# A change to a kernel

A Trainium2 kernel in raw Bass. Each change is traced through the code before it is run; then its result is given, and at the end why.

## The inputs

From the reference program:

~~~python
D_MODEL = 1024
BATCH = 1
SEQ = 256
DEPTH = 2
NSA_HEADS = 8
NSA_GROUPS = 2
NSA_HPG = NSA_HEADS // NSA_GROUPS
NSA_DK = 64
NSA_DV = 64
CMP_BLOCK = 32
CMP_STRIDE = 16
SLC_BLOCK = 64
N_SELECT = 16
WINDOW = 512
MLA_HEADS = 8
MLA_NOPE = 64
MLA_ROPE = 32
MLA_V = 64
MLA_Q_RANK = 384
MLA_KV_RANK = 256
ROPE_THETA = 10000.0
D_FF = 2816
N_MOD = 9
Q_BLOCK = 128
NORM_EPS = 1e-6
IN_SPLITS = (
    NSA_HEADS * NSA_DK,
    NSA_GROUPS * NSA_DK,
    NSA_GROUPS * NSA_DV,
    NSA_GROUPS * NSA_DK,
    NSA_GROUPS * NSA_DV,
    NSA_GROUPS * NSA_DK,
    NSA_GROUPS * NSA_DV,
    3 * NSA_HEADS,
    MLA_Q_RANK,
    MLA_KV_RANK,
    MLA_ROPE,
    2 * D_MODEL,
)
IN_TOTAL = sum(IN_SPLITS)
N_MIXERS = 2
N_A_LAYERS = (DEPTH + 1) // 2
N_B_LAYERS = DEPTH // 2
RMS_EPS = 1e-6
LRU_WIDTH = D_MODEL
LRU_HEADS = 4
LRU_BLOCK = LRU_WIDTH // LRU_HEADS
CONV_WIDTH = 4
LRU_C = 8.0
RWKV_HEAD = 64
RWKV_HEADS = D_MODEL // RWKV_HEAD
DECAY_LORA = 64
AAA_LORA = 64
GATE_LORA = 128
def setup_inputs(seed=0):
    out = dict(first_inputs(seed))
    for name, value in second_inputs(seed + 1).items():
        if name != "x":
            out[name + "_2"] = value
    return out
def setup_inputs(seed=0):
    import zlib
    import numpy as np
    out = dict(_drawn_inputs(seed))
    spreads = {}
    factors = {'cmpk_pe': 3.374,
     'mla_q_norm': 8.0,
     'mla_kv_norm': 5.332,
     'a_conv_b_2': 2.81,
     'a_gate_b_2': 8.0,
     'b_w1_2': 8.0,
     'b_w2_2': 8.0,
     'b_a0_2': 2.907,
     'b_a1_2': 2.999,
     'b_a2_2': 3.08,
     'b_gn_b_2': 33.685,
     'a_b_in_2': 3.126,
     'b_gn_g_2': 2.667}
    for name, (base, spread) in spreads.items():
        noise = np.random.default_rng([zlib.crc32(name.encode()), seed]).standard_normal(out[name].shape)
        drawn = base * np.exp(spread * noise) if base else spread * noise
        out[name] = __import__('jax').numpy.asarray(drawn.astype(out[name].dtype))
    for name, factor in factors.items():
        out[name] = (out[name] * factor).astype(out[name].dtype)
    return out
~~~

## The kernel

This version passes the check below. Parts that the changes do not touch are left out, as marked.

~~~python
import numpy as np
import concourse.bass as bass
from concourse import mybir
from contextlib import ExitStack
F32 = mybir.dt.float32
F32R = mybir.dt.float32r
BF16 = mybir.dt.bfloat16
ALU = mybir.AluOpType
ACT = mybir.ActivationFunctionType
AX = mybir.AxisListType
D = 1024
S = 256
# ... lines 13 to 22 left out
ADA_FIRST, ADA_BOOT = 16, 4
NBLOCKS = 640
OFF_Q, OFF_KC, OFF_VC, OFF_KS, OFF_VS, OFF_KW, OFF_VW, OFF_G, OFF_CQ, OFF_CKV, OFF_KR, OFF_GM = (
    0, 512, 640, 768, 896, 1024, 1152, 1280, 1304, 1688, 1944, 1976)
SMALL_COLS = [
    ("b_ada", 2 * 72), ("mla_q_norm", 2 * 3), ("mla_kv_norm", 2 * 2), ("final_norm", 8),
    ("ln_gains", 2 * 6 * 8), ("mem_norm", 8), ("conv_w", 4 * 8), ("conv_b", 8), ("b_in", 16),
    ("gate_b", 16), ("lambda", 8), ("b_out", 8), ("mu", 6 * 8), ("w0", 8), ("a0", 8), ("k_k", 8),
    ("k_a", 8), ("r_k", 8), ("gn_g", 8), ("gn_b", 8), ("pe", 4 * 16), ("cw2", 4 * 64),
# ... lines 32 to 38 stand in the diff
    for n, w in cols:
        out[n] = (at, w)
        at += w
    return out, at
CONST, NCONST = offsets(CONST_COLS)
CONST1, NCONST1 = offsets(CONST1_COLS)
CONST2, NCONST2 = offsets(CONST2_COLS)
CONSTB, NCONSTB = offsets(CONSTB_COLS)
SMALL, NSMALL = offsets(SMALL_COLS)
# ... lines 48 to 62 left out
class Lane:
# ... lines 64 to 67 left out
    def wait(self, *toks):
        for c, v in flat(toks):
            if self.seen.get(id(c), 0) < v:
                self.seen[id(c)] = v
                self.code.append(lambda e, c=c, v=v: e.wait_ge(c.sem, v))
    def op(self, fn, *toks):
        self.wait(*toks)
        self.code.append(lambda e: fn(e).then_inc(self.count.sem, 1))
        return self.count.up()
    def dma(self, out, in_, done, *toks):
        self.wait(*toks)
        self.code.append(lambda e: e.dma_start(out, in_).then_inc(done.sem, 16))
        return done.up(16)
    def last(self):
        return (self.count, self.count.n)
# ... lines 83 to 85 left out
class Ring:
    def __init__(self, bufs, free=None):
        self.bufs = bufs
        self.free = [free] * len(bufs)
        self.i = -1
    def next(self):
        self.i = (self.i + 1) % len(self.bufs)
        return self.i, self.bufs[self.i], self.free[self.i]
def trunk_program(nc, wst, smalls, consts, consts1, consts2, constsb, x_t, mem_t, c_rows, ada_w, cmp_w, out_t, last=99):
# ... lines 95 to 99 left out
    pe, act, dve, pool, sp = (Lane(count(n)) for n in ("pe", "act", "dve", "pool", "sp"))
    def everyone():
        return [pe.last(), act.last(), dve.last(), pool.last()]
    def mm(out, lhsT, rhs, start, stop, *toks):
        return pe.op(lambda e: e.matmul(out, lhsT, rhs, start=start, stop=stop, skip_group_check=True), *toks)
    def turn(out, in_, *toks, rows=0, lower=False):
        k = in_.shape[0]
        idn = ident[rows:rows + k, rows:rows + k]
        if lower:
            return mm(out, in_, idn, True, True, *toks)
        return pe.op(lambda e: e.transpose(out, in_, idn), *toks)
    def fn(out, in_, func, *toks, bias=None, scale=None, accum=None):
        kw = {}
        if bias is not None:
            kw["bias"] = bias
        if scale is not None:
            kw["scale"] = scale
        if accum is not None:
            kw["accum_out"] = accum
        return act.op(lambda e: e.activation(out, in_, func, **kw), *toks)
    def copy(out, in_, *toks, scale=None):
        return fn(out, in_, ACT.Copy, *toks, scale=scale)
    def vcopy(out, in_, *toks):
        return dve.op(lambda e: e.tensor_copy(out, in_), *toks)
    def tt(out, a, b, op, *toks):
        return dve.op(lambda e: e.tensor_tensor(out, a, b, op), *toks)
    def ts(out, a, s1, op0, *toks, s2=None, op1=None):
        if op1 is None:
            return dve.op(lambda e: e.tensor_scalar(out, a, s1, None, op0), *toks)
        return dve.op(lambda e: e.tensor_scalar(out, a, s1, s2, op0, op1), *toks)
    def stt(out, a, s, b, op0, op1, *toks, accum=None):
        if accum is not None:
            return dve.op(lambda e: e.scalar_tensor_tensor(out, a, s, b, op0, op1, accum_out=accum), *toks)
        return dve.op(lambda e: e.scalar_tensor_tensor(out, a, s, b, op0, op1), *toks)
    def zero(out, *toks, value=0.0):
        return pool.op(lambda e: e.memset(out, value), *toks)
    MUL, ADD, SUB, MAX = ALU.mult, ALU.add, ALU.subtract, ALU.max
    small = sb("small", [128, NSMALL])
    const = sb("const", [128, NCONST])
    X = sb("X", [128, KT, S])
    Uh, Ul = sb("Uh", [128, KT, S + 2], F32R), sb("Ul", [128, KT, S + 2], F32R)
    Vh, Vl = sb("Vh", [128, KT, S + 2], F32R), sb("Vl", [128, KT, S + 2], F32R)
# ... lines 142 to 149 left out
    eps = sb("eps", [128, 2])
    PS = ctx.enter_context(nc.psum_tensor("PS", [128, 8, 512], F32))
    bfree = [None] * 8
    def sm(name, j, n=1):
        at, w = SMALL[name]
        return small[:, at + j:at + j + n]
# ... lines 156 to 158 left out
    keep, kept = [count(f"keep{l}") for l in range(L)], [nc.dram_tensor(f"kept{l}", (128, 2, KT * S), F32).ap() for l in range(L)]
# ... lines 160 to 163 left out
    at = {"block": -1, "col": BW, "high": 0, "low": 0, "load": 0, "lead": SPLIT_SLOTS}
    loaded, high, split, used = {}, {}, {}, {}
# ... lines 166 to 188 left out
    def weight(key, width=128):
        if at["col"] + width > BW:
            if at["block"] >= 0:
                used[at["block"]] = pe.last()
            at["block"] += 1
            at["col"] = 0
            order.append([])
            split_low(at["block"] + max(at["lead"] - 1, 1))
            split_high(at["block"] + at["lead"])
            split_low(at["block"] + 1)
        b, c = at["block"], at["col"]
        order[b].append((key, c, width))
        at["col"] += width
        s = b % SPLIT_SLOTS
        return whi[:, s, c:c + width], wlo[:, s, c:c + width], split[b]
    def mm3(out, w, xh, xl, start, stop, *toks):
        mm(out, w[0], xh, start, False, w[2], *toks)
        mm(out, w[0], xl, False, False)
        return mm(out, w[1], xh, False, stop)
# ... lines 208 to 211 left out
    def project(b, name, lead, m, xh, xl, nk, xt, half=0):
# ... lines 213 to 216 left out
    def project_steps(tiles, lead, xh, xl, xt, n=S):
# ... lines 218 to 242 left out
        bfree[b] = d
# ... lines 244 to 246 left out
    t3 = Ring([T3[:, i, :] for i in range(3)])
    sq = Ring([SQ[:, i, :] for i in range(KT)])
    def normed(rb, tok, mul, add, xh, xl, free, src=None, st=None):
        src = X if src is None else src
# ... lines 251 to 260 left out
        for k in range(KT):
            i, t, fr = t3.next()
# ... lines 263 to 273 left out
    class Scaled:
# ... lines 275 to 277 left out
        def add(self, k, t):
            self.pend.append((k, fn(self.xh[:, k, 0:S], X[:, k, :], ACT.Identity, t, self.toks, scale=self.mul(k))))
# ... lines 280 to 283 left out
    class Squares:
# ... lines 285 to 290 left out
        def add(self, ap, t, bias=None):
            i, buf, fr = sq.next()
            if bias is None:
                s = fn(buf, ap, ACT.Square, t, fr)
            else:
                s = fn(buf, ap, ACT.Square, t, fr, bias=bias)
            self.held.append((i, buf, s))
            return s
# ... lines 299 to 312 left out
        def done(self, keep=1):
# ... lines 314 to 326 left out
        for ready in steps:
# ... lines 328 to 330 left out
    one = ExitStack()
# ... lines 332 to 340 left out
        at, w = CONST1[name]
        return const1[:, at:at + w]
    def cb(name):
        at, w = CONSTB[name]
# ... lines 345 to 356 left out
    def ada_load():
        i = ada_at["load"]
        if i < 2 * 72:
            slots, done = (ada0, ada_first) if i < ADA_FIRST else (ada, ada_done)
# ... lines 361 to 374 left out
    def modulation(l, g, plus=None, times=None):
        if (l, g) not in mod_ready:
# ... lines 377 to 380 left out
            cols = mod[:, c0:c0 + 8]
# ... lines 382 to 388 left out
    def shift_columns(l, g, xh, xl, free=None):
        _, t = modulation(l, g)
        src = mod[:, l * 72 + g * 8:l * 72 + g * 8 + 8].unsqueeze(2).broadcast_to((128, KT, 2))
        a = copy(xh[:, :, S:S + 2], src, t, free)
        return tt(xl[:, :, S:S + 2], src, xh[:, :, S:S + 2].bitcast(F32), SUB, a)
    def mem_norm(Mx, t_mx, Mh, Ml, b, free, tokens, keep=1):
# ... lines 395 to 407 left out
        for k in range(KT):
            i, x, fr = t3.next()
# ... lines 410 to 415 left out
    def mem_keys(l, KM, VM, Mh, Ml, mt, banks, free, first=()):
        ready = {}
# ... lines 418 to 452 left out
    def swiglu(l, w, xh, xl, ut, t_sh, squares_, g_mod, ahead, fence, beside=None):
# ... lines 454 to 462 left out
        rows = slice(0, S + 2)
# ... lines 464 to 491 left out
        def lower():
# ... lines 493 to 509 left out
        tiles = [(2 * c + h, 0, f"ffn{w}_{name}", c) for c in range(2) for h, name in enumerate(("gate", "up"))]
# ... lines 511 to 540 left out
    def token_mix(l, vt, t_sh, squares_, ahead, fence):
        ph = ExitStack()
        def pb(name, shape, dt=F32):
            return sb(f"{name}_{l}", shape, dt, ph)
# ... lines 545 to 555 left out
        Pb = PP[:, 0:2048].rearrange("p (h c) -> p h c", h=4)
# ... lines 557 to 563 left out
        BK = sgf[:, 3076:4036].rearrange("p (v i g n) -> p v i g n", v=2, i=16, g=2)
# ... lines 565 to 581 left out
        def rooted(b, scale=1.0):
# ... lines 583 to 633 left out
        bfree[2] = t_kz
# ... lines 635 to 645 left out
        bfree[4] = t_rot
# ... lines 647 to 682 left out
        def pairs(ap):
            return ap.rearrange("p (v g n) -> p v g n", v=2, g=2)[:, :, :, 0:15]
        hsrc = PS[0:64, 6, 0:64].rearrange("p (v x) -> p v x", v=2)[:, :, 0:30].rearrange("p v (g n) -> p v g n", g=2)
        a = copy(pairs(ga), hsrc, p, t_z)
        bfree[6] = a
# ... lines 688 to 791 left out
        def sparse_scores(i):
# ... lines 793 to 807 left out
            pv, pc = [P3[s + g].rearrange("p (n c) -> p n c", n=2) for g in range(2)], PC3[:, i % 3, :]
# ... lines 809 to 814 left out
            for g in range(2):
# ... lines 816 to 818 left out
                for r in range(2):
                    e = fn(pv[g][:, 0:n, r * 128:r * 128 + 128], PS[:, b:b + n, r * 128:r * 128 + 128], ACT.Exp, mx[g],
                           bias=st[:, 0, g, 1 + r:2 + r], accum=st[:, 1, g, 1 + r:2 + r])
# ... lines 822 to 835 left out
        def sparse_values(i):
# ... lines 837 to 840 left out
            for g in range(2):
                pv = P3[s + g].rearrange("p (n c) -> p n c", n=2)
# ... lines 843 to 974 left out
    def scaled(l, g, xh, xl, free=None):
# ... lines 976 to 1003 left out
    two = ExitStack()
# ... lines 1005 to 1008 left out
    LWh, LWl = sb("LWh", [128, 2, S], F32R, two), sb("LWl", [128, 2, S], F32R, two)
# ... lines 1010 to 1012 left out
    def post_tile(m, ps, p, parts, bias=None, scale=None):
# ... lines 1014 to 1074 left out
    def rglru(l, ut, squares_, fence):
        ph = ExitStack()
        def pb(name, shape, dt=F32):
            return sb(name, shape, dt, ph)
# ... lines 1079 to 1085 left out
        def branch_y(m, b, p):
            i, t, fr = t3.next()
# ... lines 1088 to 1120 left out
        def gated(m):
# ... lines 1122 to 1126 left out
            R, I = RI[:, m % 2, 0, :], RI[:, m % 2, 1, :]
# ... lines 1128 to 1190 left out
    def cross(l, ut, squares_, fence):
# ... lines 1192 to 1221 left out
        def values(h):
# ... lines 1223 to 1237 left out
            src = PS[:, o, :].rearrange("p (m s) -> p m s", m=2)
# ... lines 1239 to 1266 left out
    def mlp(l, ut, squares_, fence):
# ... lines 1268 to 1279 left out
        def hidden(c, p):
# ... lines 1281 to 1286 left out
            htok[c] = tt(Hl[:, hs, :, :], h, Hh[:, hs, :, :].bitcast(F32), SUB, d, q)
            rfree[c % 2] = htok[c]
        parts = Squares()
        def down(c):
            hs, n = c % NH, UPT // 2
            for m in range(KT):
                b, half = 2 + m // 2, m % 2
                for kk in range(2):
                    p = mm3(PS[:, b, half * S:half * S + S], weight(("m_w_down", (l,), 2 * c + kk, m)), Hh[:, hs, kk, :],
# ... lines 1296 to 1302 left out
        for k, p in enumerate(project_steps([(c, half, "m_w_up", 2 * c + half) for c in range(2) for half in range(2)], (l,), Vh, Vl, ut)):
# ... lines 1304 to 1315 left out
        u_free[0] = pe.last()
        ph.close()
        return parts
    def rwkv(l, squares_, fence):
        row = (slice(0, 64), slice(64, 128))
        XX = SQ
        R, V = G3[0], G3[1]
        first = ExitStack()
        Bh, Bl = sb("Bh", [128, KT, S], F32R, first), sb("Bl", [128, KT, S], F32R, first)
        ph = ExitStack()
        def pb(name, shape, dt=F32):
            return sb(name, shape, dt, ph)
        def flat2(x):
            return x.rearrange("p a s -> p (a s)")
# ... lines 1330 to 1348 stand in the diff
        d = ts(c_a, sm("a0", 0, 8), -1.0, MUL, fence)
        t_cols = [ts(c_k, sm("k_a", 0, 8), -1.0, MUL, fence, s2=1.0, op1=ADD), zero(one, fence, value=1.0), zero(half_, fence, value=-0.5),
                  zero(Pb[:, :, :, 0], fence, value=1.0)]
        def c2(name):
            at, w = CONST2[name]
            return const2[:, at:at + w]
        rb, p, jb = rms(squares_, D, 7)
        table_set("natural_log_exp_and_others")
        xx_free = [sq.free, acc_used]
        hn, pend = [], []
        def rest(keep=0):
            while len(pend) > keep:
                xl, hi, i, t, a, out = pend.pop(0)
                t3.free[i] = tt(xl, t, hi.bitcast(F32), SUB, a)
                out.append(t3.free[i])
        def mix(j, k, xh, xl, free, out):
            i, t, fr = t3.next()
            v = stt(t, XX[:, k, :], sm("mu", j * 8 + k), TP[:, k, :], MUL, ADD, hn[k], fr)
            a = copy(xh[:, k, 0:S], t, v, free)
            rest()
            pend.append((xl[:, k, 0:S], xh[:, k, 0:S], i, t, a, out))
        tw, ta, tg, tr, tk, tv = ([] for _ in range(6))
        def ranks(k):
            w = weight(("rw_l1", (), k))
            mm3(PS[:, 4, 0:S], w, Vh[:, k, 0:S], Vl[:, k, 0:S], k == 0, k == KT - 1, tw[k], bfree[4])
            return mm3(PS[:, 5, 0:S], w, Bh[:, k, :], Bl[:, k, :], k == 0, k == KT - 1, ta[k], bfree[5])
        def gate_rank(k):
            return mm3(PS[:, 6, 0:S], weight(("b_g1", (), k)), Uh[:, k, 0:S], Ul[:, k, 0:S], k == 0, k == KT - 1, tg[k], bfree[6])
        for k in range(KT):
            v = stt(TP[:, k, :], X[:, k, :], gain(l, 0)(k), rb, MUL, MUL, p, tp_free[0])
            d = tt(XX[:, k, 1:S], TP[:, k, 0:S - 1], TP[:, k, 1:S], SUB, v, fence, xx_free)
            hn.append([d, copy(XX[:, k, 0:1], TP[:, k, 0:1], v, fence, xx_free, scale=-1.0)])
            mix(1, k, Vh, Vl, fence, tw)
# ... lines 1382 to 1392 left out
        tR, lora = {}, []
        def rank_halves(n, src, t, i):
            a = copy(LWh[:, n, :], src, t, fence)
            t3.free[i] = tt(LWl[:, n, :], src, LWh[:, n, :].bitcast(F32), SUB, a)
            lora.append(t3.free[i])
        for k in range(KT):
            mix(0, k, Vh, Vl, pwa, tr)
            if k == 0:
                pg = gate_rank(KT - 1)
            else:
                p = next(products)
            if k == 2:
                i, x, fr = t3.next()
                a = [fn(x[0:64, :], PS[0:64, 4, 0:S], ACT.Tanh, pwa, fr), copy(x[64:128, :], PS[64:128, 5, 0:S], pwa, fr)]
                bfree[4], bfree[5] = a
                rank_halves(0, x, a, i)
            if k == 4:
                i, x, fr = t3.next()
                a = fn(x, PS[:, 6, 0:S], ACT.Tanh, pg, fr, scale=0.5)
                bfree[6] = a
                rank_halves(1, x, ts(x, x, 1.0, ADD, a, s2=0.5, op1=MUL), i)
        mix(2, 0, Uh, Ul, pg, tk)
        p = next(products)
        for m in range(4):
            bfree[m] = tR[m] = copy(R[:, m, :], PS[:, m, 0:S], p, fence)
        for m in range(1, KT):
            mix(2, m, Uh, Ul, pg, tk)
        rest()
        table_set("natural_log_exp_and_others")
        def values():
            for k in range(KT):
                mix(3, k, Bh, Bl, pwa, tv)
                yield
            rest()
        kv_tok, k_free, r_done = {(0, m): tR[m] for m in range(4)}, [fence, fence], []
        def product(n, m):
            xh, xl, xt = ((Vh, Vl, tr), (Uh, Ul, tk), (Bh, Bl, tv))[n]
            h = n % 2
            for k in range(KT):
                p = mm3(PS[:, 5, h * S:h * S + S], weight(("b_w_rkv", (n,), k, m)), xh[:, k, 0:S], xl[:, k, 0:S], k == 0, k == KT - 1,
                        xt[k], bfree[5] if k == 0 else None)
                if k == KT - 1:
                    dst, t = (KR[m % 2], k_free[m % 2]) if n == 1 else ((R, V)[n // 2][:, m, :], fence)
                    if n == 0 and m == KT - 1:
                        r_done.append(p)
# ... lines 1438 to 1447 stand in the diff
            t = ready[m] = {}
            r_, k_, v_ = R[:, m, :], KR[m % 2], V[:, m, :]
# ... lines 1450 to 1478 stand in the diff
            n = fn(T2, T2, ACT.Exp, n, scale=-0.5)
            ie = fn(E_, E_, ACT.Exp, pe_)
# ... lines 1481 to 1628 stand in the diff
                yield from s
        def together(steps, rest, n):
            steps, i, done = list(steps), 0, 0
            while steps:
                i += 1
# ... lines 1634 to 1640 stand in the diff
                done += 1
                next(rest, None)
        ROUNDS = 11
        order_ = [(1, 0), (0, 4), (0, 5), (2, 0), (1, 1), (2, 1), (0, 6), (0, 7)] + [(n, m) for m in range(2, KT) for n in (1, 2)]
        rest_ = then(*(product(n, m) for n, m in order_))
        for m in range(-3, KT + 1):
            gens = []
            if 0 <= m < KT:
                gens.append(states(m))
            if 0 <= m + 1 < KT:
                gens.append(inverse(m + 1))
            if 0 <= m + 2 < KT:
                gens.append(prep(m + 2))
            if m >= 1:
                gens.append(tail(m - 1))
            if m == -3:
                gens.append(values())
            together(gens, rest_, 8 * (4 if m < -1 else 2 if m + 3 < KT else 0))
        tp_free[0] = everyone()
        sq.free = [everyone()] * KT
# ... lines 1661 to 1663 left out
        u_free[0] = pe.last()
# ... lines 1665 to 1668 left out
    for l in range(L):
        if stage >= last:
# ... lines 1671 to 1676 left out
        ahead = Scaled(Vh, Vl, gain(l, 2))
        squares_, up = post_norm(l, 1, parts, 6, ahead)
        stage = 9 + 3 * l - 1
        if stage >= last:
# ... lines 1681 to 1693 left out
    done = count("done")
    sp.dma(out_t, X[:], done, everyone())
    sp.wait((done, done.n))
# ... lines 1697 to 1715 left out
def constant_arrays():
    def maker(table, n):
        c = np.zeros((128, n), np.float32)
# ... lines 1719 to 1724 left out
    c2, put2 = maker(CONST2, NCONST2)
    b, putb = maker(CONSTB, NCONSTB)
    p = np.arange(128)
    put0("ident", np.eye(128, dtype=np.float32))
    put0("ones", np.ones((128, 128), np.float32))
    inv = np.power(np.float32(10000.0), -np.arange(16, dtype=np.float32) / np.float32(16)).astype(np.float32)
    ang = np.arange(S, dtype=np.float32)[None, :] * inv[:, None]
    cos, sin = np.cos(ang).astype(np.float32), np.sin(ang).astype(np.float32)
    rot = np.concatenate([cos, cos, -sin, sin], 0)
    scale = np.float32(96 ** -0.5)
    plain = np.full((64, S), scale, np.float32)
    put("tabe", np.concatenate([plain, rot * scale], 0))
    put("tabo", np.concatenate([rot * scale, plain], 0))
    put("krtab", rot)
    put("stack", (np.arange(64)[:, None] % 32 == p[None, :] % 32).astype(np.float32))
    put("rowmask", (p >= 31).astype(np.float32)[:, None])
    eye = np.eye(128, dtype=np.float32)
    putb("slopes", np.concatenate([eye * 2.0 ** -(h + 1) for h in range(8)], 1))
# ... lines 1743 to 1745 left out
    end = np.arange(16) * 16 + 31
    def comp(t):
        d = np.where(end[None, :] <= t[:, None], -(t[:, None] - end[None, :]), NEG)
        d[:, 15] = NEG
        return d
    putb("alibi", np.concatenate([diag, diag, comp(p), full, full, comp(p + 128)], 1).astype(np.float32))
    putb("identb", eye)
    putb("causal", tri.astype(np.float32))
    put2("headones", (p[:, None] // 64 == p[None, :] // 64).astype(np.float32))
    put2("chunkmask", np.broadcast_to(np.arange(S) % 64 != 0, (128, S)).astype(np.float32))
    r, q = p[:, None] % 64, np.arange(64)[None, :]
# ... lines 1757 to 1764 stand in the diff
HEAD_ROWS = np.concatenate([np.arange(64) + (g * 4 + j) * 64 for j in range(4) for g in range(2)])
def columns(v):
    return v.reshape(-1, 128).T
def weight_unit(i, key):
    name, lead, k = key[0], key[1], key[2]
    m = key[3] if len(key) > 3 else 0
    rows = slice(k * 128, k * 128 + 128)
    cols = slice(m * 128, m * 128 + 128)
    l = lead[0] if lead else 0
    if name in ("ffn1_gate", "ffn1_up", "ffn1_down", "ffn2_gate", "ffn2_up", "ffn2_down", "w_branch_b", "w_out"):
        return i[name][l][rows, cols]
    if name == "w_branch_a":
        return i[name][l][HEAD_ROWS[rows], cols]
    if name == "w_q":
        return i["w_in"][l][rows][:, HEAD_ROWS[cols]]
    start = {"w_kc": OFF_KC, "w_vc": OFF_VC, "w_ks": OFF_KS, "w_kw": OFF_KW, "w_cqkv": OFF_CQ, "w_gm": OFF_GM}
    if name in start:
        o = start[name] + m * 128
        return i["w_in"][l][rows, o:o + 128]
    if name == "w_kr":
        r = OFF_KR + np.array(list(range(32)) + list(range(16, 32)) + list(range(16)))
        return i["w_in"][l][rows][:, np.concatenate([r, r])]
    if name == "w_nat":
        r = np.concatenate([np.arange(128) + OFF_VS, np.arange(128) + OFF_VW, np.arange(24) + OFF_G])
        return i["w_in"][l][rows][:, r]
    if name == "w_uq":
        rope = np.array(list(range(64, 96)) + list(range(80, 96)) + list(range(64, 80)))
        plain = np.arange(64)
        r = np.concatenate([rope, plain] if m % 2 else [plain, rope]) + m * 96
        return i["mla_w_uq"][l][rows][:, r]
    if name == "w_uk":
        return i["mla_w_uk"][l][rows, cols]
    if name == "w_uv":
        return i["mla_w_uv"][l][rows]
    if name in ("c_w_kv", "c_w_q", "c_w_o", "m_w_up", "m_w_down", "a_w_in", "a_w_out"):
        return i[name + "_2"][l][rows, cols]
    if name == "c_w_kv_n":
        return i["c_w_kv_2"][l][rows, D + m * 256:D + m * 256 + 256]
    if name == "a_gate_w":
        h, j = m // 2, m % 2
        return i["a_gate_w_2"][0][key[4], h][rows, j * 128:j * 128 + 128]
# ... lines 1806 to 1821 left out
        at, _ = SMALL[name]
# ... lines 1823 to 1845 left out
def kernel(**inputs):
# ... lines 1847 to 1862 left out
    for n in arrays:
        arrays[n] = np.ascontiguousarray(arrays[n])
        args.append(nc.dram_tensor(n, arrays[n].shape, mybir.dt.from_np(arrays[n].dtype), kind="ExternalInput").ap())
# ... lines 1866 to 1876 left out
~~~

## The check

Each version is built for the chip and then run in the instruction-level simulator with its race detector on. The run must end, and the outputs must be finite and agree with the reference within bounds. A version can fail by a data race, a semaphore race, a deadlock, NaN or inf, wrong values, a read of memory that it has not written, or a refusal by the build. The simulator fills memory that was never written with NaN and refuses most reads of bytes that still belong to an earlier tile.

## Change 1, to the kernel above

~~~diff
--- before.py
+++ after.py
@@ -32,7 +32,7 @@
 ]
 CONST_COLS = [("ident", 128), ("ones", 128)]
 CONST1_COLS = [("tabe", 256), ("tabo", 256), ("krtab", 256), ("stack", 128), ("rowmask", 1)]
-CONST2_COLS = [("headones", 128), ("chunkmask", 256), ("gmask", 128), ("lvl", 64 + 5 * 32), ("center", 128), ("eye64", 64)]
+CONST2_COLS = [("headones", 128), ("chunkmask", 256), ("gmask", 128), ("lvl", 6 * 64), ("center", 128), ("eye64", 64)]
 CONSTB_COLS = [("slopes", 8 * 128), ("alibi", 544), ("identb", 128), ("causal", 128)]
 def offsets(cols):
     at, out = 0, {}
@@ -1330,19 +1330,17 @@
         def ch(x):
             return x.rearrange("p (c s) -> p c s", c=4)
         const2 = pb("const2", [128, NCONST2])
-        ARb, VTb, Pb = pb("AR", [128, 3, 4, 128]), pb("VT", [128, 3, S]), pb("Pd", [128, 3, 4, 65])
-        q_ = pb("q_", [128, S])
         KVf, TPf, SQf, Gf = flat2(KV[:, :, :]), flat2(TP[:, :, :]), flat2(SQ[:, :, :]), flat2(G3[2][:, :, :])
-        GM = [[KVf[:, 1024 * e + 512 * n:1024 * e + 512 * n + 512].rearrange("p (c t) -> p c t", c=4) for n in range(2)] for e in range(3)]
-        BK = KVf[:, 3072:3584].rearrange("p (n c s) -> p n c s", n=2, c=4)
-        LT, sqt = ch(KVf[:, 3584:3840]), KVf[:, 3840:4096]
+        ARb, Pb, UVb = pb("AR", [128, 3, 4, 128]), pb("Pd", [128, 3, 4, 65]), pb("UV", [128, 2, 4, 128])
+        GM = [KVf[:, 1024 * e:1024 * e + 1024].rearrange("p (h c t) -> p h c t", h=2, c=4) for e in range(3)]
+        BK, HX = KVf[:, 3072:3584], KVf[:, 3584:4096].rearrange("p (q t) -> p q t", q=4)
         KR = [Gf[:, 256 * i:256 * i + 256] for i in range(2)]
-        E_, TA, KK, T1, T2 = (Gf[:, 512 + 256 * i:768 + 256 * i] for i in range(5))
-        BN = [TPf[:, 512 * e:512 * e + 512].rearrange("p (n c s) -> p n c s", n=2, c=4) for e in range(3)]
-        ST, UU, WB = ([TPf[:, 1536 + 128 * i + 64 * j:1600 + 128 * i + 64 * j] for j in range(2)] for i in range(3))
-        SP = TPf[:, 1920:1984]
-        XI, XT = SQf[:, 0:256], [SQf[:, 256 + 256 * i:512 + 256 * i] for i in range(2)]
-        ZI = [SQf[:, 768 + 256 * n:1024 + 256 * n] for n in range(5)]
+        E_, TA, KK, T1, T2, sqt = (Gf[:, 512 + 256 * i:768 + 256 * i] for i in range(6))
+        BN = [TPf[:, 512 * e:512 * e + 512].rearrange("p (c j) -> p c j", c=4) for e in range(3)]
+        XT = [TPf[:, 1536 + 256 * i:1792 + 256 * i].rearrange("p (q t) -> p q t", q=4) for i in range(2)]
+        ZB = [SQf[:, 512 * i:512 * i + 512].rearrange("p (q t) -> p q t", q=4) for i in range(2)]
+        UV = [UVb[:, 0, :, :], UVb[:, 1, :, :], SQf[:, 1024:1536].rearrange("p (c i) -> p c i", c=4)]
+        ST, SP, WB = [SQf[:, 1536 + 64 * i:1600 + 64 * i] for i in range(2)], SQf[:, 1664:1728], SQf[:, 1728:1856]
         t_const2 = pool.dma(const2[:], consts2, ld_const2, fence)
         c_w, c_a, c_k, one, half_ = lru[:, 0:8], lru[:, 8:16], lru[:, 16:24], lru[:, 24:25], lru[:, 25:26]
         d = ts(c_w, sm("w0", 0, 8), -1.0, MUL, fence)
@@ -1438,10 +1436,13 @@
                     kv_tok[n, m] = bfree[5] = copy(dst, PS[:, 5, h * S:h * S + S], p, t)
                 yield
         heads, mask = c2("headones"), c2("gmask").unsqueeze(1).broadcast_to((128, 4, 128))
-        eye = c2("eye64").unsqueeze(1).broadcast_to((128, 4, 64))
-        both = [(c, h, row[h], slice(c * 64, c * 64 + 64)) for c in range(4) for h in range(2)]
-        used = {n: fence for n in ("E", "TA", "KK", "T1", "T2", "sqt", "b", "k", "LT", "AR0", "AR1", "AR2", "VT0", "VT1", "VT2", "P0", "P1",
-                                   "P2", "G0", "G1", "G2", "B0", "B1", "B2", "X0", "X1", "W0", "W1", "U0", "U1", "S0", "S1", "ZI", "XI", "q")}
+        by_rows = [(c, h) for pair in range(2) for h in range(2) for c in (2 * pair, 2 * pair + 1)]
+        slots = BK.rearrange("p (a x s) -> p a x s", a=2, s=64)
+        BKs = (slots[:, :, 0::3, :], slots[:, :, 1:3, :])
+        BKc = BK.rearrange("p (c x) -> p c x", c=4)
+        pairs = lambda x: x.rearrange("p (a j s) -> p a j s", a=2, j=2)
+        used = {n: fence for n in ("E", "TA", "KK", "T1", "T2", "sqt", "BK", "AR0", "AR1", "AR2", "P0", "P1", "P2", "G0", "G1", "G2",
+                                   "B0", "B1", "B2", "V0", "V1", "V2", "X0", "X1", "Z0", "Z1", "HX", "W", "S0", "S1")}
         ready, otok = {}, []
         def prep(m):
             e = m % 3
@@ -1450,29 +1451,30 @@
             AR, Pd = ARb[:, e, :, :], Pb[:, e, :, :]
             w = weight(("rw_l2", (), 0, m))
             wa, wb = ((w[0][r], w[1][r], w[2]) for r in row)
-            pw = mm3(PS[:, 0, 0:S], wa, LWh[0:64, 0, :], LWl[0:64, 0, :], True, True, lora[0], bfree[0])
-            pa = mm3(PS[:, 2, 0:S], wb, LWh[64:128, 0, :], LWl[64:128, 0, :], True, True, lora[0], bfree[2])
-            ae = fn(E_, PS[:, 0, 0:S], ACT.Exp, pw, used["E"], t_cols, bias=c_w[:, m:m + 1], scale=-1.0)
-            aa = fn(TA, PS[:, 2, 0:S], ACT.Exp, pa, used["TA"], t_cols, bias=c_a[:, m:m + 1], scale=-1.0)
-            bfree[0], bfree[2] = ae, aa
+            pw = mm3(PS[:, 2, 0:S], wa, LWh[0:64, 0, :], LWl[0:64, 0, :], True, True, lora[0], bfree[2])
+            pa = mm3(PS[:, 3, 0:S], wb, LWh[64:128, 0, :], LWl[64:128, 0, :], True, True, lora[0], bfree[3])
+            ae = bfree[2] = fn(E_, PS[:, 2, 0:S], ACT.Exp, pw, used["E"], t_cols, bias=c_w[:, m:m + 1], scale=-1.0)
+            aa = bfree[3] = fn(TA, PS[:, 3, 0:S], ACT.Exp, pa, used["TA"], t_cols, bias=c_a[:, m:m + 1], scale=-1.0)
             t_sq = fn(sqt, k_, ACT.Square, kv_tok[1, m], used["sqt"], scale=sm("k_k", m))
             kk = fn(KK, k_, ACT.Identity, kv_tok[1, m], used["KK"], scale=sm("k_k", m))
             yield
-            pn = used["sqt"] = mm(PS[:, 0, 0:S], heads, sqt, True, True, t_sq, bfree[0], t_const2)
+            pn = used["sqt"] = mm(PS[:, 2, 0:S], heads, sqt, True, True, t_sq, bfree[2], t_const2)
             ae = fn(E_, E_, ACT.Ln, ae, t_cols, bias=one)
             aa = fn(TA, TA, ACT.Ln, aa, t_cols, bias=one)
             yield
-            for c, h, r, s in both:
-                pv = turn(PS[r, 3, s], v_[r, s], kv_tok[2, m], bfree[3], rows=h * 64, lower=h == 1)
+            for c in (0, 1, 2, 3):
+                pv = mm(PS[row[1 - c % 2], 3, c // 2 * 128:c // 2 * 128 + 128], v_[:, c * 64:c * 64 + 64], c2("center"), True, True,
+                        kv_tok[2, m], bfree[3])
             ae = fn(E_, E_, ACT.Exp, ae, bias=half_, scale=-1.0)
             aa = fn(TA, TA, ACT.Exp, aa, scale=-1.0)
-            n = ts(T2, PS[:, 0, 0:S], 1e-24, MAX, pn, used["T2"])
-            bfree[0] = n
+            n = bfree[2] = ts(T2, PS[:, 2, 0:S], 1e-24, MAX, pn, used["T2"])
             yield
             cl = dve.op(lambda e: e.tensor_tensor_scan(E_, c2("chunkmask"), E_, 0.0, MUL, ADD), ae, t_const2)
             f = fn(T1, TA, ACT.Identity, aa, used["T1"], t_cols, bias=c_k[:, m:m + 1], scale=sm("k_a", m))
             n = fn(T2, T2, ACT.Ln, n)
-            t["vt"] = bfree[3] = copy(VTb[:, e, :], PS[:, 3, 0:S], pv, used[f"VT{e}"])
+            for j, r in enumerate(row):
+                o = row[1 - j]
+                t["v"] = bfree[3] = copy(UV[e][o, j::2, :], PS[o, 3, 0:256].rearrange("p (a i) -> p a i", a=2), pv, used[f"V{e}"], tv[-1])
             yield
             kp = tt(k_, k_, T1, MUL, f, kk)
             t["p"] = pe_ = fn(Pd[:, :, 1:65], ch(E_), ACT.Exp, cl, used[f"P{e}"], t_cols, scale=-1.0)
@@ -1481,148 +1483,137 @@
             yield
             kk = tt(KK, KK, T2, MUL, n)
             d1 = tt(AR[:, :, 64:128], ch(r_), Pd[:, :, 1:65], MUL, pe_, kv_tok[0, m], used[f"AR{e}"])
-            bk = tt(BK[:, 1, :, :], ch(k_), ch(E_), MUL, kp, ie, used["k"])
+            bk = tt(BKs[1], pairs(k_), pairs(E_), MUL, kp, ie, used["BK"])
             b = tt(T2, KK, TA, MUL, kk)
             yield
             d2 = used["KK"] = stt(AR[:, :, 0:64], ch(KK), -1.0, Pd[:, :, 0:64], MUL, MUL, kk, pe_, used[f"AR{e}"])
-            bb = tt(BK[:, 0, :, :], ch(T2), ch(E_), MUL, b, ie, used["b"])
+            bb = tt(BKs[0], pairs(T2), pairs(E_), MUL, b, ie, used["BK"])
             used["E"], used["T2"], used["TA"] = [bk, bb], bb, [b, f]
             t["ar"] = [d1, d2]
-            for n, src in ((1, bk), (0, bb)):
-                for c, h, r, s in both:
-                    p = mm(PS[r, 2 + n, c * 128:c * 128 + 128], BK[r, n, c, :], AR[r, c, :], True, True, src, d1, d2, bfree[2 + n])
-                if n:
-                    pk = p
-            pb_ = p
+            pg = [None, None]
+            for h, r in enumerate(row):
+                for c in range(4):
+                    pg[h] = mm(PS[:, 2 + h, c * 128:c * 128 + 128], BKc[r, c, :], AR[r, c, :], True, True, bk, bb, d1, d2, bfree[2 + h])
             d = stt(T1, r_, sm("r_k", m), k_, MUL, MUL, kp)
             k_free[m % 2] = [d, bk, t_sq, kk]
             yield
-            gk = tt(GM[e][1], PS[:, 3, :].rearrange("p (c t) -> p c t", c=4), mask, MUL, pk, used[f"G{e}"])
-            bfree[3] = gk
-            gb = tt(GM[e][0], PS[:, 2, :].rearrange("p (c t) -> p c t", c=4), mask, MUL, pb_, used[f"G{e}"])
-            p = mm(PS[:, 0, 0:S], heads, T1, True, True, d, bfree[0])
-            yield
-            t["g"] = [gk, gb]
-            for n in range(2):
-                for c, h, r, s in both:
-                    pt = turn(PS[r, 2, n * S + c * 64:n * S + c * 64 + 64], BK[r, n, c, :], gb, rows=h * 64, lower=h == 1)
-            used["b"] = used["k"] = pt
-            yield
-            t["bn"] = copy(BN[e], PS[:, 2, :].rearrange("p (n c s) -> p n c s", n=2, c=4), pt, used[f"B{e}"], tv[-1])
-            bfree[2] = t["bn"]
-            used["T1"] = p
-            t["bo"] = bfree[0] = tt(v_, v_, PS[:, 0, 0:S], MUL, p, pv)
-            yield
-        lvl0 = c2("lvl")[:, 0:64].unsqueeze(1).broadcast_to((128, 4, 64))
-        t_eye = []
+            t["g"] = []
+            for h in range(2):
+                bfree[2 + h] = tt(GM[e][:, h, :, :], PS[:, 2 + h, :].rearrange("p (c t) -> p c t", c=4), mask, MUL, pg[h], used[f"G{e}"])
+                t["g"].append(bfree[2 + h])
+            for c in range(4):
+                pt = used["BK"] = turn(PS[:, 2, c * 128:c * 128 + 128], BKc[:, c, :], bfree[2])
+            yield
+            t["b"] = bfree[2] = copy(BN[e], PS[:, 2, :].rearrange("p (c j) -> p c j", c=4), pt, used[f"B{e}"], tv[-1])
+            p = used["T1"] = mm(PS[:, 3, 0:S], heads, T1, True, True, d, bfree[3])
+            yield
+            t["bo"] = bfree[3] = tt(v_, v_, PS[:, 3, 0:S], MUL, p, pv)
+            yield
+        t_zero = []
         def inverse(m):
-            t, xt = ready[m], XT[m % 2]
-            if not t_eye:
-                t_eye.extend(vcopy(ch(z), eye, tv[-1], t_const2) for z in ZI)
-            t["lt"] = tt(LT, GM[m % 3][0][:, :, 0:64], eye, ADD, t["g"], used["LT"])
-            d = tt(ch(xt), LT, lvl0, MUL, t["lt"], used[f"X{m % 2}"], tv[-1])
-            yield
-            for c, h, r, s in both:
-                p = turn(PS[r, 4, s], xt[r, s], d, bfree[4], rows=h * 64, lower=h == 1)
-            x = bfree[4] = copy(XI, PS[:, 4, 0:256], p, tv[-1], used["XI"])
-            yield
+            t, e, x = ready[m], m % 3, m % 2
+            if not t_zero:
+                t_zero.extend(zero(z, fence, tv[-1]) for z in ZB)
+            def lvl(n):
+                return c2("lvl")[:, 64 * n:64 * n + 64].unsqueeze(1).broadcast_to((128, 4, 64))
+            for j, r in enumerate(row):
+                d = tt(HX[r, :, 0:64].rearrange("p (h a) t -> p h a t", h=2), GM[e][r, :, j::2, 0:64],
+                       c2("eye64")[r].unsqueeze(1).unsqueeze(1).broadcast_to((64, 2, 2, 64)), ADD, t["g"], used["HX"], t_const2)
+            d = tt(HX[:, :, 64:128], HX[:, :, 0:64], lvl(0), MUL, d)
+            yield
+            for q in range(4):
+                for j, r in enumerate(row):
+                    p = turn(PS[r, 4, q * 64:q * 64 + 64], HX[r, q, 64:128], d, bfree[4], rows=j * 64, lower=j == 1)
+            for j, r in enumerate(row):
+                z = bfree[4] = copy(ZB[0][r, :, j * 64:j * 64 + 64], PS[r, 4, 0:256].rearrange("p (q t) -> p q t", q=4), p, used["Z0"], t_zero)
+            yield
+            hx = d
             for n in range(1, 6):
-                b = 2 ** n
-                pairs = 32 // b
-                def blocks(ap, n):
-                    return ap.rearrange("p (n two b) -> p n two b", two=2, b=b)
-                even = blocks(XI, n)[:, :, 0, :]
-                odd = blocks(xt, n)[:, :, 1, :]
-                zi = ZI[n - 1]
-                for c, h, r, s in both:
-                    q = slice(c * pairs, c * pairs + pairs)
-                    p = mm(PS[r, 4, 256 + c * 32:288 + c * 32], LT[r, c, :], even[r, q, :], True, True, x, t["lt"], bfree[4])
-                lm = c2("lvl")[:, 64 + 32 * (n - 1):96 + 32 * (n - 1)].rearrange("p (n b) -> p n b", b=b).unsqueeze(1).broadcast_to((128, 4, pairs, b))
-                z = bfree[4] = tt(zi.rearrange("p (c n two b) -> p c n two b", c=4, two=2, b=b)[:, :, :, 0, :],
-                                    PS[:, 4, 256:384].rearrange("p (c n b) -> p c n b", c=4, b=b), lm, MUL, p, t_eye, used["ZI"])
-                if n == 5:
-                    used["LT"] = used["XI"] = p
+                old, new = ZB[(n - 1) % 2], ZB[n % 2]
+                cols = slice(0, 64) if n == 1 else slice(64, 128) if n == 5 else slice(0, 128)
+                w = cols.stop - cols.start
+                for q in range(4):
+                    for j, r in enumerate(row):
+                        p = mm(PS[r, 4, q * 64:q * 64 + 64], HX[r, q, 0:64], old[r, q, j * 64:j * 64 + 64], True, True, z, hx, bfree[4])
+                for q in range(4):
+                    px = used[f"Z{(n - 1) % 2}"] = mm(PS[:, 0, q * w:q * w + w], old[:, q, :], HX[:, q, cols], True, True, bfree[0])
+                for j, r in enumerate(row):
+                    z = bfree[4] = tt(new[r, :, j * 64:j * 64 + 64], PS[r, 4, 0:256].rearrange("p (q t) -> p q t", q=4),
+                                      lvl(n)[r], MUL, p, used[f"Z{n % 2}"], t_zero)
+                hx = bfree[0] = copy(HX[:, :, cols], PS[:, 0, 0:4 * w].rearrange("p (q t) -> p q t", q=4), px)
                 yield
-                for c, h, r, s in both:
-                    q = slice(c * pairs, c * pairs + pairs)
-                    if n < 5:
-                        p = mm(PS[r, 4, c * 32:c * 32 + 32], xt[r, s], blocks(zi, n)[r, q, 0, :], True, True, z, bfree[4])
-                    p = mm(PS[r, 4, 128 + c * 32:160 + c * 32], zi[r, s], odd[r, q, :], True, True, z, bfree[4])
-                if n < 5:
-                    dst = SQf[:, 0:2 * (256 + 256 * (m % 2) + b)].rearrange("p (t w) -> p t w", t=2)[:, :, 0:256]
-                    dst = dst.rearrange("p t (n two b) -> p t n two b", two=2, b=b)[:, :, :, 0, :]
-                    x = bfree[4] = copy(dst, PS[:, 4, 0:256].rearrange("p (t n b) -> p t n b", t=2, b=b), p)
-                else:
-                    t["x"] = bfree[4] = copy(odd, PS[:, 4, 128:256].rearrange("p (n b) -> p n b", b=b), p)
-                    used["ZI"] = p
-                yield
+            for q in range(4):
+                px = mm(PS[:, 0, q * 64:q * 64 + 64], new[:, q, :], HX[:, q, 64:128], True, True, z, hx, bfree[0])
+            used["Z1"] = used["HX"] = px
+            t["x"] = bfree[0] = copy(XT[x], PS[:, 0, 0:256].rearrange("p (q t) -> p q t", q=4), px, used[f"X{x}"], tv[-1])
+            yield
         def states(m):
-            e = m % 3
-            t, AR, VT, Pd, (gb, gk), xt = ready[m], ARb[:, e, :, :], VTb[:, e, :], Pb[:, e, :, :], GM[e], XT[m % 2]
-            for c, h, r, s in both:
-                mm(PS[r, 6, s], gk[r, c, 0:64], VT[r, s], c == 0, False, t["vt"], t["g"], bfree[6])
-            for c, h, r, s in both:
-                if c < 3:
-                    mm(PS[r, 6, S + c * 64:S + c * 64 + 64], BN[e][r, 1, c, :], VT[r, s], False, False, t["bn"])
+            e, x, y = m % 3, m % 2, (7, 1)[m % 2]
+            t, AR, Pd, G, uv, bn, xt = ready[m], ARb[:, e, :, :], Pb[:, e, :, :], GM[e], UV[e], BN[e], XT[x]
+            started = set()
+            for c, h in by_rows:
+                j, o = c % 2, row[1 - c % 2]
+                w = (c // 2 * 2 + h) * 64
+                mm(PS[row[j], 6, w:w + 64], G[o, h, c, 0:64], uv[o, c, h * 64:h * 64 + 64], j not in started, False, t["v"], t["g"], bfree[6])
+                started.add(j)
             s_tok = None
             y_done = [used["S0"], used["S1"]]
             for c in range(4):
-                j, cs = c % 2, slice(c * 64, c * 64 + 64)
-                sk = slice(S + c * 64, S + c * 64 + 64)
-                us = slice(S + j * 64, S + j * 64 + 64)
+                j, a = c % 2, c // 2 * 128
+                r, ys = row[j], slice(c * 64, c * 64 + 64)
                 if c:
-                    for h, r in enumerate(row):
-                        p = mm(PS[r, 6, cs], AR[r, c, 0:64], ST[j][r], False, True, s_tok)
-                else:
-                    p = pe.last()
-                a = copy(WB[j], PS[:, 6, cs], p, used[f"W{j}"], t["bn"])
-                yield
-                for h, r in enumerate(row):
-                    p = used[f"W{j}"] = mm(PS[r, 7, us], xt[r, cs], WB[j][r], True, True, a, t["x"], bfree[7])
+                    for h, rh in enumerate(row):
+                        mm(PS[r, 6, a + h * 64:a + h * 64 + 64], AR[rh, c, 0:64], ST[j][rh], False, True, s_tok)
+                ta_ = copy(WB[r, :], PS[r, 6, a:a + 128], pe.last(), used["W"], tv[-1])
                 if 0 < c < 3:
                     sp = fn(SP, ST[j], ACT.Identity, s_tok, scale=Pd[:, c, 64:65])
-                u = bfree[7] = vcopy(UU[j], PS[:, 7, us], p, used[f"U{j}"])
+                yield
+                for h in range(2):
+                    p = mm(PS[r, y, S + a + h * 64:S + a + h * 64 + 64], xt[r, h * 2 + c // 2, :], WB[r, h * 64:h * 64 + 64], True, True,
+                           ta_, t["x"], bfree[y])
+                used["W"] = p
+                u = vcopy(uv[r, c, :], PS[r, y, S + a:S + a + 128], p, used[f"V{e}"])
                 yield
                 if c < 3:
-                    for h, r in enumerate(row):
-                        p = mm(PS[r, 6, sk], BN[e][r, 0, c, :], UU[j][r], False, True, u)
+                    for h, rh in enumerate(row):
+                        p = mm(PS[rh, 6, S + c * 64:S + c * 64 + 64], bn[:, c, h * 64:h * 64 + 64], uv[:, c, h * 64:h * 64 + 64], False, True,
+                               u, t["b"])
+                    sk = PS[:, 6, S + c * 64:S + c * 64 + 64]
                     if c:
-                        s_tok = stt(ST[1 - j], PS[:, 6, sk], Pd[:, c, 64:65], SP, MUL, ADD, p, y_done[1 - j], sp)
+                        s_tok = stt(ST[1 - j], sk, Pd[:, c, 64:65], SP, MUL, ADD, p, y_done[1 - j], sp)
                     else:
-                        s_tok = ts(ST[1 - j], PS[:, 6, sk], Pd[:, c, 64:65], MUL, p, y_done[1 - j], t["p"])
-                for n in range(3 if c else 2):
-                    for h, r in enumerate(row):
-                        lhs, rhs = ((VT[r, cs], gk[r, c, 64:128]), (UU[j][r], gb[r, c, 64:128]), (ST[j][r], AR[r, c, 64:128]))[n]
-                        p = mm(PS[r, 7, cs], lhs, rhs, n == 0, n == (2 if c else 1), u, bfree[7])
-                used[f"U{j}"] = y_done[j] = p
+                        s_tok = ts(ST[1 - j], sk, Pd[:, c, 64:65], MUL, p, y_done[1 - j], t["p"])
+                for h, rh in enumerate(row):
+                    p = mm(PS[rh, y, ys], uv[:, c, h * 64:h * 64 + 64], G[:, h, c, 64:128], True, c == 0, u, bfree[y])
+                if c:
+                    for h, rh in enumerate(row):
+                        p = mm(PS[rh, y, ys], ST[j][rh], AR[rh, c, 64:128], False, True)
+                y_done[j] = p
                 yield
             t["y"] = p
-            bfree[6] = [s_tok, a]
+            bfree[6] = [s_tok, ta_]
             used["S0"], used["S1"] = y_done
-            for n in ("AR", "VT", "P", "G", "B"):
-                used[f"{n}{e}"] = [p, s_tok]
-            used[f"X{m % 2}"] = p
+            for n in ("AR", "P", "G", "B", "V"):
+                used[f"{n}{e}"] = [p, s_tok, u]
+            used[f"X{x}"] = p
         def tail(m):
-            t = ready[m]
-            i, y, fr = t3.next()
-            a = bfree[7] = copy(y, PS[:, 7, 0:S], t["y"], fr)
-            yield
-            pc = mm(PS[:, 1, 0:S], c2("center"), y, True, True, a, t_const2, bfree[1])
-            s = fn(q_[:, :], PS[:, 1, 0:S], ACT.Square, pc, used["q"])
-            yield
-            p = mm(PS[:, 1, S:2 * S], heads, q_[:, :], True, True, s, bfree[1])
-            a = fn(q_[:, :], PS[:, 1, S:2 * S], ACT.Ln, p, bias=eps[:, 1:2], scale=1.0 / 64)
-            yield
-            pg = mm3(PS[:, 1, S:2 * S], weight(("b_g2", (), 0, m)), LWh[:, 1, :], LWl[:, 1, :], True, True, a, lora[1])
-            a = fn(q_[:, :], q_[:, :], ACT.Exp, a, scale=-0.5)
-            yield
-            d = used["q"] = bfree[1] = stt(y, PS[:, 1, 0:S], sm("gn_g", m), q_[:, :], MUL, MUL, a, pg)
-            d = stt(y, y, sm("gn_b", m), V[:, m, :], ADD, ADD, d, t["bo"])
-            d = bfree[1] = tt(y, y, PS[:, 1, S:2 * S], MUL, d, pg)
-            yield
-            a = copy(Vh[:, m, 0:S], y, d, r_done[0])
-            yield
-            d = t3.free[i] = tt(Vl[:, m, 0:S], y, Vh[:, m, 0:S].bitcast(F32), SUB, a)
+            t, b = ready[m], (7, 1)[m % 2]
+            i, q, fr = t3.next()
+            a = fn(q, PS[:, b, 0:S], ACT.Square, t["y"], fr)
+            yield
+            p = mm(PS[:, b, S:2 * S], heads, q, True, True, a)
+            a = fn(q, PS[:, b, S:2 * S], ACT.Ln, p, bias=eps[:, 1:2], scale=1.0 / 64)
+            yield
+            pg = mm3(PS[:, b, S:2 * S], weight(("b_g2", (), 0, m)), LWh[:, 1, :], LWl[:, 1, :], True, True, a, lora[1])
+            a = fn(q, q, ACT.Exp, a, scale=-0.5)
+            yield
+            d = stt(q, PS[:, b, 0:S], sm("gn_g", m), q, MUL, MUL, a, pg)
+            d = stt(q, q, sm("gn_b", m), V[:, m, :], ADD, ADD, d, t["bo"])
+            d = bfree[b] = tt(q, q, PS[:, b, S:2 * S], MUL, d)
+            yield
+            a = copy(Vh[:, m, 0:S], q, d, r_done[0])
+            yield
+            d = t3.free[i] = tt(Vl[:, m, 0:S], q, Vh[:, m, 0:S].bitcast(F32), SUB, a)
             otok.append(d)
         def then(*steps):
             for s in steps:
@@ -1634,7 +1625,7 @@
                 for s in list(steps):
                     if next(s, "end") == "end":
                         steps.remove(s)
-                while done < min(n, n * i // ROUNDS):
+                while done < min(n, n * i // (11 if m == -3 else ROUNDS)):
                     done += 1
                     next(rest, None)
             while done < n:
@@ -1757,8 +1748,7 @@
     put2("gmask", np.concatenate([r < q, r <= q], 1).astype(np.float32))
     def level(t, s, b):
         return (t == s) | ((t // (2 * b) == s // (2 * b)) & (t // b % 2 == 1) & (s // b % 2 == 0))
-    even = [np.arange(64) // b % 2 == 0 for b in (2, 4, 8, 16, 32)]
-    put2("lvl", np.concatenate([level(q, r, 1)] + [level(r, q, 2 ** (n + 1))[:, c] for n, c in enumerate(even)], 1).astype(np.float32))
+    put2("lvl", np.concatenate([level(q, r, 1)] + [level(r, q, 2 ** n) for n in range(1, 6)], 1).astype(np.float32))
     put2("center", eye - (p[:, None] // 64 == p[None, :] // 64).astype(np.float32) / 64)
     put2("eye64", (r == q).astype(np.float32))
     return c, c1, c2, b
~~~

### Trace

1. Hunks in order.
   - `CONST2_COLS`: `lvl` goes from 224 to 384 columns.
   - Buffers: `VT` and `q_` go, `UVb` comes. `KVf`, `Gf`, `TPf` and `SQf` are cut anew.
   - Setup: `both` and `eye` go. `by_rows`, `BKs`, `BKc`, `pairs` and new `used` keys come.
   - `prep`: banks 0/2/3 become 2/3. V is transposed and centred by one matmul into bank 3. b and k are interleaved in `BK`.
   - `inverse`: block-diagonal `ZB`, `HX`, banks 4 and 0.
   - `states`: U and V stacked in `UV`, bank 6, and bank `y` = 7 or 1.
   - `tail`: centring removed, bank `b`, and `q` from `t3`.
   - `together` and the `lvl` constants.

2. Space. `VT` (3·256) plus `q_` (256) is 1024 floats, and `UVb` (2·4·128) is also 1024. `const2` grows by 160 floats, 640 bytes per partition. The SBUF total cannot be formed from the printed lines.
   - `KVf`: `GM` 0–3072, `BK` to 3584, `HX` 4·128 to 4096.
   - `Gf`: the sixth slice is 1792–2048.
   - `TPf`: `BN` to 1536, `XT` to 2048.
   - `SQf`: `ZB` to 1024, `UV[2]` to 1536, `ST` to 1664, `SP` to 1728, `WB` to 1856.

   All fit in their sources and none overlap. `lvl` is built from 1+5 arrays of 64 columns, matching `6 * 64`.

3. Layout of `BK`. `slots` has x=0..3 per chunk pair, with b at `0::3` and k at `1:3`. An even chunk is therefore [b,k] and an odd chunk [k,b]. `pg[h]` puts slot·s on 128 partitions, so the b rows of chunk c lie at `row[c%2]`. V is written at `row[1 - c % 2]` by `pv`, and U at `row[j]` by `vcopy(uv[r, c, :]...)`. The full-height contraction `bn[:, c, ...]` with `uv[:, c, ...]` thus pairs b with U and k with V. The evacuation `UV[e][o, j::2, :]` from columns `c // 2 * 128` agrees for c=0 and c=3.

4. Does `lhsT` orientation hold in `states`? `G[o, h, c, 0:64]` against V gives [t,i] at `row[j]`. `AR[rh]` against `ST` adds [t,i] in the same columns `a+h*64`. `xt[r, h*2 + c//2, :]` reads q = h·2+a, as `HX` orders it. y uses `uv` as stationary and gives [i,t] on `rh`. The meanings match.

5. Accumulation bits in bank 6. The first two of `by_rows` are c=0 and c=1, so `j not in started` is true once for partitions 0–63 and once for 64–127. The Trainium skill states that a first matmul clears the whole bank on its quadrants. Later columns, the state columns from S on included, find clear bits and overwrite. In bank `y` at c=2, both heads start before the two `ST` matmuls add, and no earlier column is still open. The u matmuls start in columns S+a, where nothing accumulates.

6. Is the centring still right? U, the state and y are linear in V along i, so centring V's columns with the symmetric `center` centres y. The bonus uses the uncentred `v_`. `t["bo"]` overwrites `v_` only after `p`, which follows `pv` on the PE queue, where matmuls complete in order.

7. The inverse. Let H = I+N (N strictly upper) and X0 = `lvl(0)`·H.
   - `ZB[0]` is X0 transposed.
   - n=1: p = (X0·H)ᵀ, masked at b=2, is E1ᵀ. H becomes X0·H while X stays.
   - n=2: `cols` is 0:128, so X becomes E1·X0 = X1 and H becomes X1·H. p, read before the update, is (X1·H)ᵀ masked at b=4.
   - n=5: p = (X4·H)ᵀ masked at b=32, and X becomes X4.
   - The last `px` gives E5·X4, the full inverse.

   The masks keep a unit diagonal and the partition-odd, column-even block, which is the transposed side needed.

8. Hazards in `inverse`. At n=2 `new` is `ZB[0]`, and the write waits `used["Z0"]`, the `px` of n=1. `HX` is rewritten after `px`, and p precedes `px` on PE. Bank 0 is reused under `bfree[0]` and bank 4 under `bfree[4]`. Off-diagonal blocks of `ZB` are zeroed by Pool after `tv[-1]`, and both the first copy and every masked write wait `t_zero`. They are never written again. At the end `used["Z1"]` and `used["HX"]` are the final `px`.

9. Are the `SQf`/`TPf` reuses ordered behind the last `mix` reads? `BN`, `XT`, `ZB`, `WB` and the V half of `UV` wait `tv[-1]` directly. `ST` and `SP` lack it by name, yet `ts(ST[1 - j]...)` waits p, which waits u, which waits `ta_`, which waits `tv[-1]`. `values()` finishes at m=-3, before any `prep`, so `tv[-1]` is final.

10. Banks 6 and `y`. The ACT read `ta_` waits `pe.last()`, which at c=0 is the last `G` matmul. PE's next bank 6 write is the state matmul, which waits u, behind `ta_`. The DVE read of `sk` gives `s_tok`, which the next `AR` matmul waits for. `bfree[6] = [s_tok, ta_]` covers the next m. In bank `y` the y matmuls wait u.

11. `tail`. `states(m)` and `tail(m-1)` use opposite banks, and `tail(m-2)` has finished emission an iteration earlier, leaving `bfree[b]`. Square, then the `heads` matmul into S:2S, then Ln, then `mm3`, each wait on the one before. The first `stt` waits a and pg. Each DVE operation reads at most one PSUM tensor. Bank 1 at m=1 starts from `tR[1]`.

12. `prep` banks. pw/pa, then pn/pv, then pg go through `bfree[2]` and `bfree[3]` in turn. The four 128-wide transposes wait the bank 2 mask product, and the bonus matmul waits the bank 3 one. `used["BK"] = pt` follows pg on PE. Products ready: 32 steps at m=-3 give (1,0) and (2,0), 32 at m=-2 give (1,1) and (2,1), and 16 at m=-1 give (1,2) and (2,2), each before its `prep`.

13. `mm(PS[r, 6, ...], AR[rh, c, 0:64], ST[j][rh], ...)` writes the same bank and quadrants from row tile 0 and row tile 64, back to back. The Trainium skill warns that two row tiles writing one bank × quadrant at once collide on silicon. It also says that matmuls start and complete in program order, which does not by itself separate overlapping tiles. Whether the simulator's detector models overlap inside the PE queue is not shown. This remains an open risk.

14. Operand rules. Vector operations with two SBUF inputs start on the same rows (`GM[e][r]` with `c2("eye64")[r]`). Patterns have at most three free dimensions. Pool only touches SBUF. The `together` edit leaves 11 in both arms, since `ROUNDS = 11` stands.

15. Weighing. The algebra, the slots and the waits close. The riskiest new access is the stacked `uv[:, c, ...]` read, closed by `u` and `t["v"]`. What remains is the row-tile pair in step 13 and the extra 640 bytes. The forecast is a pass.

Verdict before the run: it passes the check (chance of passing: 77 in 100).

### Result

The version failed with a data race.

~~~text
PsumBankConflict: PSUM bank conflict (core 0): PE WRITE(PS) and the earlier PE WRITE(PS) both use PSUM bank 6, partitions 64-95, and nothing orders them: the earlier instruction is PE instruction #13427 and engine PE is only synchronized with PE instructions through #13402. PSUM collision: two Tensor Engine matmuls from different row tiles (stationary operands at SBUF partitions 0 and 64, tiling mode 64x64) write the same PSUM bank quadrant (partitions 64-127 and 64-127) without ordering. The PE array runs different row tiles of one tiling mode concurrently; on trn2 this is NRT error 1004 (PSUM_COLLISION) at 4 or more fp32 columns per matmul and silently wrong sums at 1-2 columns.
Prior Instruction I-25555 :  PE Matmult wait:S[dve]>=2239 out=[dt.float32@PS_set+265216:[[4096, 64], [1, 64]]] in=[dt.float32@SQ_set+1600:[[2048, 64], [1, 64]], dt.float32@AR_set+128:[[1536, 64], [1, 64]]] start_tensor_calc=False stop_tensor_calc=True tile_size=(64, 64) tile_position=(0, 64)  update:S[pe]++1
Current Instruction I-25556 :  PE Matmult out=[dt.float32@PS_set+265280:[[4096, 64], [1, 64]]] in=[dt.float32@SQ_set+132672:[[2048, 64], [1, 64]], dt.float32@AR_set+98432:[[1536, 64], [1, 64]]] start_tensor_calc=False stop_tensor_calc=True tile_size=(64, 64) tile_position=(64, 64)  update:S[pe]++1
~~~

## Trying a fix

Step 13 found it. Bank 6 offsets 265216 and 265280 are heads 0 and 1 of chunk 1, from row tiles 0 and 64; only the first needed a new wait, DVE 2239. The second must wait for the first's completion. No other printed pair shares this slip.

~~~diff
--- before.py
+++ after.py
@@ -1563,6 +1563,7 @@
                 r, ys = row[j], slice(c * 64, c * 64 + 64)
                 if c:
+                    p = s_tok
                     for h, rh in enumerate(row):
-                        mm(PS[r, 6, a + h * 64:a + h * 64 + 64], AR[rh, c, 0:64], ST[j][rh], False, True, s_tok)
+                        p = mm(PS[r, 6, a + h * 64:a + h * 64 + 64], AR[rh, c, 0:64], ST[j][rh], False, True, p)
                 ta_ = copy(WB[r, :], PS[r, 6, a:a + 128], pe.last(), used["W"], tv[-1])
                 if 0 < c < 3:
~~~

Head 0 still waits for `s_tok`; head 1 now waits for head 0's completion count, so the two row tiles cannot overlap. Waiting on an earlier PE instruction closes no cycle, and no memory is added. In bank `y`, the `ST` matmuls keep each head on its own partitions, though they follow full-height matmuls without a wait. The run stopped at the first state product, so later chunks and `tail` are untested. A pass is likely. Chance of passing: 83 in 100.

The patched version passed the check.

The run confirms that making head 1's state matmul wait for head 0's orders the reported pair, and no second fault showed; the patched version was not run on a chip. This cures the fault: the wait holds PE until the first row tile has finished, at chunks 1, 2 and 3 of every `m`. It gives up the overlap of those two matmuls. The stacked layout stays.

## Why change 1 failed

The deciding rule stands on the Trainium skill's PSUM page: different row tiles may not write one bank × quadrant at the same time, and software must order them.

Before the change, `mm(PS[r, 6, cs], AR[r, c, 0:64], ST[j][r], ...)` gave each row tile output quadrants of its own.

A chip would be harmed: the message names error 1004 at four or more fp32 columns, and these matmuls have 64.

The trace in hindsight. Step 13 quoted the right pair and the right rule, then left it as "an open risk" because the simulator's detector was "not shown". Step 15 listed it as a remaining risk and still forecast a pass. Its "the waits close" was false, since no wait separated this pair, and this pair, not the stacked `uv` read, was the riskiest new access. Yet the stated check fails "a data race", and step 13 had the warning in hand. Both `mm` calls take the same `s_tok`, which the first has already waited for, so the second adds no order. Completion in program order does not stop the tiles overlapping, as step 13 itself said.

Step 10 listed bank 6 orderings between engines but omitted this PE–PE pair. Step 4 checked only the meaning of the same lines.

The 640 bytes that step 15 kept as a risk were no obstacle: the failing version and the patched version both built and ran.

To carry over. When a change lets matmuls run from different row tiles of one tiling mode, such as operands that start at partitions 0 and 64, while their outputs share partitions, list the PE writes by row tile, bank and quadrant, neighbours in the queue or not. Require a wait, direct or through another engine, or an explicit drain between two such row tiles of one tiling mode that meet in one bank and quadrant. Program order on PE does not supply it.
